# Two transformer layers: differential attention, then sliding-window attention with sinks

A Trainium2 kernel in Tile, and a series of changes to it. Each change is traced through the code, then its result is given.

The kernel keeps the residual `xs` in SBUF and runs differential attention, an FFN, sliding-window attention and a second FFN over 512 tokens in four blocks of 128. Weights and activations are split into a high and a low F32R part (`hi`/`lo`), and `mm3` sums three matmuls into one PSUM bank; `split_evac` uses the scalar and vector engines to evacuate a bank into such a pair. PSUM tiles come from two tags of four banks each, `acc` for the projections and `att` mainly for transposes, scores and attention outputs. Attention outputs wait in `oh`/`ol` tiles until `o_proj`, which stands after all heads in the code, adds them to `xs`. The framework derives every semaphore from the recorded reads and writes of tiles, and a tile waits for a slot of its tag at its first write.

## The inputs

The reference program's inputs, by name, type and shape:

~~~text
x: float32 [1, 512, 1024]
positions: int32 [1, 512]
attn_norm: float32 [2, 1024]
ffn_norm: float32 [2, 1024]
w_gate_up: float32 [2, 1024, 5632]
w_down: float32 [2, 2816, 1024]
da_w_qkv: float32 [1, 1024, 3072]
da_q_norm: float32 [1, 2, 64]
da_k_norm: float32 [1, 2, 64]
da_lambda: float32 [1, 4, 64]
da_subln: float32 [1, 128]
da_w_o: float32 [1, 1024, 1024]
kv_norm: float32 [1024]
w_kv: float32 [1024, 512]
k_norm: float32 [64]
sw_w_q: float32 [1, 1024, 1024]
sw_q_norm: float32 [1, 64]
sw_sinks: float32 [1, 16]
sw_w_o: float32 [1, 1024, 1024]
~~~

## The kernel

This version passes the check below.

~~~python
import math
from contextlib import ExitStack
import concourse.bass as bass
import concourse.tile as tile
from concourse import mybir
from concourse.masks import make_identity
from concourse._compat import with_exitstack
F32 = mybir.dt.float32
F32R = mybir.dt.float32r
I32 = mybir.dt.int32
AF = mybir.ActivationFunctionType
ALU = mybir.AluOpType
AX = mybir.AxisListType
PSUM = bass.MemoryType.PSUM
P = 128
S = 512
NT = S // P
D = 1024
KT = D // P
HD = 64
FFN = 2816
NQ = FFN // 256
EPS = 1e-6
NEG = -1e30
SCALE = 0.125
LAM0 = 0.8 - 0.6 * math.exp(-0.3 * 0)
BOOST = 400
RAWB = 3
HLB = 4
def two_pi_parts():
    rest, parts = 2.0 * math.pi, []
    for _ in range(5):
        e = math.floor(math.log2(rest))
        step = 2.0 ** (e - 7)
        part = math.floor(rest / step) * step
        parts.append(part)
        rest -= part
    parts.append(rest)
    return parts
@with_exitstack
def tile_yoco_hybrid(
    ctx: ExitStack,
    tc: tile.TileContext,
    x_in: bass.AP,
    positions: bass.AP,
    attn_norm: bass.AP,
    ffn_norm: bass.AP,
    w_gate_up: bass.AP,
    w_down: bass.AP,
    da_w_qkv: bass.AP,
    da_q_norm: bass.AP,
    da_k_norm: bass.AP,
    da_lambda: bass.AP,
    da_subln: bass.AP,
    da_w_o: bass.AP,
    kv_norm: bass.AP,
    w_kv: bass.AP,
    k_norm: bass.AP,
    sw_w_q: bass.AP,
    sw_q_norm: bass.AP,
    sw_sinks: bass.AP,
    sw_w_o: bass.AP,
    inv_freq: bass.AP,
    out: bass.AP,
):
    nc = tc.nc
    count = [0]
    def nm(s):
        count[0] += 1
        return f"{s}_{count[0]}"
    cp = ctx.enter_context(tc.tile_pool(name="cp", bufs=1))
    xp = ctx.enter_context(tc.tile_pool(name="xp", bufs=1))
    wp = ctx.enter_context(tc.tile_pool(name="wp", bufs=1))
    sp = ctx.enter_context(tc.tile_pool(name="sp", bufs=1))
    ps = ctx.enter_context(tc.tile_pool(name="ps", bufs=1, space=PSUM))
    def acc(tag="acc"):
        return ps.tile([P, 512], F32, name=nm("acc"), tag=tag, bufs=4)
    def att():
        return ps.tile([P, 512], F32, name=nm("att"), tag="att", bufs=4)
    def small(shape, tag, bufs=4, dt=F32):
        return sp.tile(shape, dt, name=nm(tag), tag=tag, bufs=bufs)
    xs = xp.tile([P, NT, D], F32, name="xs")
    xv = x_in[0].rearrange("(t p) d -> p t d", p=P)
    for t in range(NT):
        eng = nc.sync if t % 2 == 0 else nc.scalar
        eng.dma_start(out=xs[:, t, :], in_=xv[:, t, :])
    grow = wp.tile([25, P], F32, name="grow", tag="raw", bufs=RAWB)
    nc.gpsimd.dma_start(out=grow[0:16, :], in_=attn_norm.rearrange("l (k p) -> (l k) p", p=P))
    nc.gpsimd.dma_start(out=grow[16:24, :], in_=kv_norm.rearrange("(k p) -> k p", p=P))
    nc.gpsimd.dma_start(out=grow[24:25, :], in_=da_subln)
    ident = cp.tile([P, P], F32, name="ident")
    make_identity(nc, ident)
    gps = att()
    nc.tensor.transpose(gps[:, 0:25], grow, ident[0:25, 0:25])
    gT = cp.tile([P, 25], F32, name="gT")
    nc.vector.tensor_copy(gT, gps[:, 0:25])
    gsub = cp.tile([P, 1], F32, name="gsub")
    nc.vector.tensor_scalar(gsub, gT[:, 24:25], 1.0 - LAM0, None, op0=ALU.mult)
    def rsq(dst, v, shape, eng=None):
        eng = eng or nc.vector
        n = shape[1]
        y = small([P, 32], "rsq_y", bufs=2)[:, 0:n]
        w = small([P, 32], "rsq_w", bufs=2)[:, 0:n]
        eng.tensor_scalar(w.bitcast(I32), v.bitcast(I32), 1, None, op0=ALU.logical_shift_right)
        eng.tensor_scalar(y.bitcast(I32), w.bitcast(I32), -1.0, float(0x5F3759DF), op0=ALU.mult, op1=ALU.add)
        for it in range(3):
            eng.tensor_tensor(w, y, y, op=ALU.mult)
            eng.scalar_tensor_tensor(w, w, -0.5, v, op0=ALU.mult, op1=ALU.mult)
            eng.scalar_tensor_tensor(dst if it == 2 else y, w, 1.5, y, op0=ALU.add, op1=ALU.mult)
    def load_w(src, a, b, gains=None, lo_eng=None):
        lo_eng = lo_eng or nc.vector
        with tc.high_priority(offset=BOOST):
            raw = wp.tile([P, a, b], F32, name=nm("raw"), tag="raw", bufs=RAWB)
            nc.sync.dma_start(out=raw, in_=src)
            hi = wp.tile([P, a, b], F32R, name=nm("hi"), tag="hi", bufs=HLB)
            lo = wp.tile([P, a, b], F32R, name=nm("lo"), tag="lo", bufs=HLB)
            if gains is None:
                nc.scalar.copy(hi, raw)
                lo_eng.tensor_tensor(lo, raw, hi.bitcast(F32), op=ALU.subtract)
            else:
                for i in range(a):
                    nc.scalar.activation(hi[:, i, :], raw[:, i, :], AF.Copy, scale=gains[i])
                    lo_eng.scalar_tensor_tensor(
                        lo[:, i, :], raw[:, i, :], gains[i], hi[:, i, :].bitcast(F32),
                        op0=ALU.mult, op1=ALU.subtract,
                    )
        return hi, lo
    def mm3(dst, sh, sl, mh, ml, start, stop):
        nc.tensor.matmul(dst, sh, mh, start=start, stop=False)
        nc.tensor.matmul(dst, sh, ml, start=False, stop=False)
        nc.tensor.matmul(dst, sl, mh, start=False, stop=stop)
    def split_evac(hi, lo, src):
        nc.scalar.copy(hi, src)
        nc.vector.tensor_tensor(lo, src, hi.bitcast(F32), op=ALU.subtract)
    def new_hT():
        hh = xp.tile([P, KT, S], F32R, name=nm("hTh"), tag="hTh", bufs=1)
        hl = xp.tile([P, KT, S], F32R, name=nm("hTl"), tag="hTl", bufs=1)
        return hh, hl
    def transpose_in(hT, src, t, halves=(0, 1)):
        for h in halves:
            pt = att()
            for j in range(4):
                k = 4 * h + j
                nc.tensor.transpose(pt[:, j * P:(j + 1) * P], src[:, k * P:(k + 1) * P], ident)
            sl = (slice(None), slice(4 * h, 4 * h + 4), slice(t * P, (t + 1) * P))
            split_evac(hT[0][sl], hT[1][sl], pt.rearrange("p (j q) -> p j q", q=P))
    def gemm_tok(units, hT, width, kts, per_unit, tag="acc"):
        pts = [acc(tag) for _ in range(NT)]
        for k in range(kts):
            hi, lo = units[k // per_unit]
            for t in range(NT):
                tk = slice(t * P, (t + 1) * P)
                mm3(pts[t][:, 0:width], hT[0][:, k, tk], hT[1][:, k, tk],
                    hi[:, k % per_unit, :], lo[:, k % per_unit, :], k == 0, k == kts - 1)
        return pts
    junk = sp.tile([P, D], F32, name="junk")
    def sumsq(dst, src):
        nc.scalar.activation(junk, src, AF.Square, accum_out=dst)
    hT = new_hT()
    ssx = cp.tile([P, NT], F32, name="ssx")
    rx = cp.tile([P, NT], F32, name="rx")
    rx2 = cp.tile([P, NT], F32, name="rx2")
    def row_stats():
        for t in range(NT):
            sumsq(ssx[:, t:t + 1], xs[:, t, :])
        nc.vector.tensor_scalar(ssx, ssx, 1.0 / D, EPS, op0=ALU.mult, op1=ALU.add)
        rsq(rx, ssx, [P, NT])
        nc.vector.scalar_tensor_tensor(rx2, rx, 1.0 / HD, rx, op0=ALU.mult, op1=ALU.mult)
    for t in range(NT):
        transpose_in(hT, xs[:, t, :], t)
    row_stats()
    ones = cp.tile([P, 2], F32, name="ones")
    nc.gpsimd.memset(ones, 1.0)
    maskD = cp.tile([P, 512], F32, name="maskD")
    nc.gpsimd.memset(maskD, 0.0)
    nc.gpsimd.affine_select(out=maskD[:, 384:512], in_=maskD[:, 384:512], pattern=[[-1, P]],
                            compare_op=ALU.is_ge, fill=NEG, base=0, channel_multiplier=1)
    maskS = cp.tile([P, 256], F32, name="maskS")
    nc.gpsimd.memset(maskS, 0.0)
    nc.gpsimd.affine_select(out=maskS[:, 0:P], in_=maskS[:, 0:P], pattern=[[1, P]],
                            compare_op=ALU.is_gt, fill=NEG, base=0, channel_multiplier=-1)
    nc.gpsimd.affine_select(out=maskS[:, P:256], in_=maskS[:, P:256], pattern=[[-1, P]],
                            compare_op=ALU.is_ge, fill=NEG, base=0, channel_multiplier=1)
    cosd = cp.tile([P, NT, 32], F32, name="cosd")
    sind = cp.tile([P, NT, 32], F32, name="sind")
    Cd = cp.tile([P, NT, 2, P], F32, name="Cd")
    Sd = cp.tile([P, NT, 2, P], F32, name="Sd")
    gsw = cp.tile([P, 2, HD], F32, name="gsw")
    nlam = cp.tile([P, 1], F32, name="nlam")
    sinkb = cp.tile([P, 16], F32, name="sinkb")
    nc.gpsimd.dma_start(out=sinkb, in_=sw_sinks[0].partition_broadcast(P))
    with tc.tile_pool(name="init", bufs=1) as ip:
        posi = ip.tile([P, NT], I32, name="posi")
        nc.gpsimd.dma_start(out=posi, in_=positions.rearrange("o (t p) -> p (o t)", p=P))
        invb = ip.tile([P, 32], F32, name="invb")
        nc.gpsimd.dma_start(out=invb, in_=inv_freq[0].partition_broadcast(P))
        gda = ip.tile([P, 2, P], F32, name="gda")
        nc.gpsimd.dma_start(out=gda[:, 0, :], in_=da_q_norm[0].rearrange("c e -> (c e)").partition_broadcast(P))
        nc.gpsimd.dma_start(out=gda[:, 1, :], in_=da_k_norm[0].rearrange("c e -> (c e)").partition_broadcast(P))
        nc.gpsimd.dma_start(out=gsw[:, 0, :], in_=sw_q_norm[0].partition_broadcast(P))
        nc.gpsimd.dma_start(out=gsw[:, 1, :], in_=k_norm.partition_broadcast(P))
        lamb = ip.tile([P, 4, HD], F32, name="lamb")
        nc.gpsimd.dma_start(out=lamb.rearrange("p a b -> p (a b)"),
                            in_=da_lambda[0].rearrange("a b -> (a b)").partition_broadcast(P))
        posf = ip.tile([P, NT], F32, name="posf")
        nc.vector.tensor_copy(posf, posi)
        ang = ip.tile([P, NT, 32], F32, name="ang")
        nc.vector.tensor_tensor(ang, posf.unsqueeze(2).to_broadcast([P, NT, 32]),
                                invb.unsqueeze(1).to_broadcast([P, NT, 32]), op=ALU.mult)
        magic = 1.5 * 2.0 ** 23
        turns = ip.tile([P, NT, 32], F32, name="turns")
        nc.vector.tensor_scalar(turns, ang, 1.0 / (2.0 * math.pi), magic, op0=ALU.mult, op1=ALU.add)
        nc.vector.tensor_scalar(turns, turns, -magic, None, op0=ALU.add)
        for part in two_pi_parts():
            nc.vector.scalar_tensor_tensor(ang, turns, -part, ang, op0=ALU.mult, op1=ALU.add)
        lim = 3.1415925
        nc.vector.tensor_scalar(ang, ang, lim, -lim, op0=ALU.min, op1=ALU.max)
        nc.scalar.activation(sind, ang, AF.Sin)
        nc.vector.scalar_tensor_tensor(turns, ang, -1.0, ang, op0=ALU.mult, op1=ALU.min)
        nc.vector.tensor_scalar(turns, turns, math.pi / 2, None, op0=ALU.add)
        nc.scalar.activation(cosd, turns, AF.Sin)
        for j in range(2):
            for c in range(4):
                gv = gda[:, j, c * 32:(c + 1) * 32].unsqueeze(1).to_broadcast([P, NT, 32])
                nc.gpsimd.tensor_tensor(Cd[:, :, j, c * 32:(c + 1) * 32], cosd, gv, op=ALU.mult)
                nc.gpsimd.tensor_tensor(Sd[:, :, j, c * 32:(c + 1) * 32], sind, gv, op=ALU.mult)
                if c % 2 == 1:
                    sl = Sd[:, :, j, c * 32:(c + 1) * 32]
                    nc.gpsimd.tensor_scalar(sl, sl, -1.0, None, op0=ALU.mult)
        lprod = ip.tile([P, 2, HD], F32, name="lprod")
        nc.vector.tensor_tensor(lprod, lamb[:, 0::2, :], lamb[:, 1::2, :], op=ALU.mult)
        lsum = ip.tile([P, 2], F32, name="lsum")
        nc.vector.tensor_reduce(out=lsum, in_=lprod, axis=AX.X, op=ALU.add)
        nc.scalar.activation(lsum, lsum, AF.Exp)
        nc.vector.tensor_tensor(nlam, lsum[:, 1:2], lsum[:, 0:1], op=ALU.subtract)
        nc.vector.tensor_scalar(nlam, nlam, -LAM0, None, op0=ALU.add)
    def head_stats(ap, ts, groups):
        n = NT * groups
        ss = small([P, 32], "hss", bufs=2)[:, 0:n].rearrange("p (t g) -> p t g", g=groups)
        for t in range(NT):
            sq = ap.tile([P, 512], F32, name=nm("sq"), tag="u", bufs=3)[:, 0:groups * HD]
            nc.scalar.activation(sq, ts[t], AF.Square)
            nc.vector.tensor_reduce(out=ss[:, t, :], in_=sq.rearrange("p (g e) -> p g e", e=HD), axis=AX.X, op=ALU.add)
        nc.vector.tensor_tensor(ss, ss, rx2.unsqueeze(2).to_broadcast([P, NT, groups]), op=ALU.mult)
        flat = ss.rearrange("p t g -> p (t g)")
        nc.vector.tensor_scalar(flat, flat, EPS, None, op0=ALU.add)
        scl = small([P, 32], "hscl", bufs=2)[:, 0:n]
        rsq(scl, flat, [P, n])
        scl3 = scl.rearrange("p (t g) -> p t g", g=groups)
        nc.vector.tensor_tensor(scl3, scl3, rx.unsqueeze(2).to_broadcast([P, NT, groups]), op=ALU.mult)
        return scl3
    def rope(ap, t, scl, groups, C, Sn, view):
        t3 = t.rearrange("p (g e) -> p g e", e=HD)
        nc.vector.tensor_tensor(t3, t3, scl.unsqueeze(2).to_broadcast([P, groups, HD]), op=ALU.mult)
        u = ap.tile([P, 512], F32, name=nm("u"), tag="u", bufs=3)[:, 0:groups * HD]
        nc.gpsimd.tensor_tensor(view(u), view(t), Sn, op=ALU.mult)
        nc.vector.tensor_tensor(view(t), view(t), C, op=ALU.mult)
        u3 = u.rearrange("p (g e) -> p g e", e=HD)
        tds = []
        for g in range(0, groups, 4):
            td = ap.tile([P, 4, 2, HD], F32, name=nm("td"), tag="td", bufs=3)
            gs = slice(g, g + 4)
            nc.vector.tensor_tensor(td[:, :, 0, 0:32], t3[:, gs, 0:32], u3[:, gs, 32:64], op=ALU.add)
            nc.vector.tensor_tensor(td[:, :, 0, 32:64], t3[:, gs, 32:64], u3[:, gs, 0:32], op=ALU.add)
            nc.scalar.copy(td[:, :, 1, :], td[:, :, 0, :])
            tds.append(td)
        return tds
    def dup_transpose(td, g0):
        pt = att()
        for g in range(4):
            nc.tensor.transpose(pt[:, g * P:(g + 1) * P], td[g0 // 4][:, g].rearrange("p a e -> p (a e)"), ident)
        return pt
    def q_evac(ap, pt):
        qh = ap.tile([P, 512], F32R, name=nm("qh"), tag="qh", bufs=2)
        ql = ap.tile([P, 512], F32R, name=nm("ql"), tag="ql", bufs=2)
        split_evac(qh, ql, pt)
        return qh, ql
    def k_evac(kT, t, pt):
        src = pt.rearrange("p (g q) -> p g q", q=P)
        dst = kT[:, :, t * P:(t + 1) * P]
        nc.scalar.copy(dst, src)
        nc.vector.tensor_tensor(dst[HD:P], src[HD:P], dst[HD:P].bitcast(F32), op=ALU.subtract)
    wq3 = da_w_qkv[0].rearrange("(k p) (s n) -> p k s n", p=P, s=3)
    def da_attention(ap, pair, qk_pts, v_gemm):
        ts = []
        for t in range(NT):
            tt = ap.tile([P, 512], F32, name=nm("t"), tag="t", bufs=4)
            nc.scalar.copy(tt, qk_pts[t])
            ts.append(tt)
        scl = head_stats(ap, ts, 8)
        v_pts = v_gemm()
        vs = []
        for t in range(NT):
            vh = ap.tile([P, 256], F32R, name=nm("vh"), tag="vh", bufs=5)
            vl = ap.tile([P, 256], F32R, name=nm("vl"), tag="vl", bufs=5)
            nc.scalar.activation(vh, v_pts[t][:, 0:256], AF.Copy, scale=rx[:, t:t + 1])
            nc.vector.scalar_tensor_tensor(vl, v_pts[t][:, 0:256], rx[:, t:t + 1], vh.bitcast(F32),
                                           op0=ALU.mult, op1=ALU.subtract)
            vs.append((vh, vl))
        kT = ap.tile([P, 4, S], F32R, name=nm("kT"), tag="kT", bufs=1)
        outs = []
        for hf in range(2):
            aT = []
            for h in range(2):
                aT.append([[ap.tile([P, 2, 256], F32R, name=nm("aT"), tag=f"aT{e}", bufs=4) for _ in range(1 + hf)] for e in range(2)])
            for i in (2 * hf, 2 * hf + 1):
                n = (i + 1) * P
                def view(z):
                    return z.rearrange("p (j h e) -> p j h e", j=2, h=2)
                C = Cd[:, i].unsqueeze(2).to_broadcast([P, 2, 2, P])
                Sn = Sd[:, i].unsqueeze(2).to_broadcast([P, 2, 2, P])
                td = rope(ap, ts[i], scl[:, i, :], 8, C, Sn, view)
                k_evac(kT, i, dup_transpose(td, 4))
                qh, ql = q_evac(ap, dup_transpose(td, 0))
                mx = small([P, 4], "mx")
                sm = small([P, 4], "sm")
                sb = []
                for h in range(2):
                    sh = ap.tile([P, 2, 512], F32, name=nm("s"), tag="s", bufs=3)
                    for c in range(2):
                        g = 2 * h + c
                        pt = att()
                        gq = slice(g * P, (g + 1) * P)
                        nc.tensor.matmul(pt[:, 0:n], qh[:, gq], kT[:, g, 0:n], start=True, stop=False)
                        nc.tensor.matmul(pt[:, 0:n], ql[:, gq], kT[:, g, 0:n], start=False, stop=True)
                        nc.vector.tensor_tensor_reduce(
                            out=sh[:, c, 0:n], in0=pt[:, 0:n], in1=maskD[:, 512 - n:512], scale=1.0, scalar=-3e38,
                            op0=ALU.add, op1=ALU.max, accum_out=mx[:, g:g + 1])
                    sb.append(sh)
                nc.vector.tensor_scalar(mx, mx, -SCALE, None, op0=ALU.mult)
                for h in range(2):
                    for c in range(2):
                        g = 2 * h + c
                        nc.scalar.activation(sb[h][:, c, 0:n], sb[h][:, c, 0:n], AF.Exp, bias=mx[:, g:g + 1],
                                             scale=SCALE, accum_out=sm[:, g:g + 1])
                rs = small([P, 4], "rs")
                nc.vector.reciprocal(rs, sm)
                cl = small([P, 2], "cl")
                nc.vector.tensor_scalar(cl, rs[:, 1::2], nlam, None, op0=ALU.mult)
                for h in range(2):
                    p0, p1 = sb[h][:, 0, 0:n], sb[h][:, 1, 0:n]
                    nc.vector.tensor_scalar(p0, p0, rs[:, 2 * h:2 * h + 1], None, op0=ALU.mult)
                    nc.vector.scalar_tensor_tensor(p0, p1, cl[:, h:h + 1], p0, op0=ALU.mult, op1=ALU.add)
                    pt = att()
                    for j in range(i + 1):
                        nc.tensor.transpose(pt[:, j * P:(j + 1) * P], p0[:, j * P:(j + 1) * P], ident)
                    for jp in range(0, i + 1, 2):
                        w = min(2, i + 1 - jp)
                        sl = (slice(None), slice(0, w), slice((i % 2) * P, (i % 2) * P + P))
                        split_evac(aT[h][0][jp // 2][sl], aT[h][1][jp // 2][sl],
                                   pt[:, jp * P:(jp + w) * P].rearrange("p (j q) -> p j q", q=P))
            po = att()
            for h in range(2):
                nj = 2 + 2 * hf
                for j in range(nj):
                    lo_c = P if j == nj - 1 else 0
                    mm3(po[:, h * 256 + lo_c:(h + 1) * 256],
                        vs[j][0][:, h * P:(h + 1) * P], vs[j][1][:, h * P:(h + 1) * P],
                        aT[h][0][j // 2][:, j % 2, lo_c:256], aT[h][1][j // 2][:, j % 2, lo_c:256], j == 0, j == nj - 1)
            osb = ap.tile([P, 512], F32, name=nm("osb"), tag="osb", bufs=3)
            nc.scalar.copy(osb, po)
            osq = ap.tile([P, 512], F32, name=nm("osq"), tag="osb", bufs=3)
            nc.scalar.activation(osq, osb, AF.Square)
            pss = att()
            for m in range(4):
                nc.tensor.matmul(pss[:, 2 * m:2 * m + 2], osq[:, m * P:(m + 1) * P], ones, start=True, stop=True)
            so = small([P, 4], "so")
            nc.vector.tensor_scalar(so, pss[:, 0:8:2], 1.0 / P, EPS, op0=ALU.mult, op1=ALU.add)
            ro = small([P, 4], "ro")
            rsq(ro, so, [P, 4])
            pb = att()
            for m in range(4):
                nc.tensor.transpose(pb[:, m * P:(m + 1) * P], ro[:, m:m + 1].to_broadcast([P, P]), ident)
            nc.vector.scalar_tensor_tensor(osb, osb, gsub, pb, op0=ALU.mult, op1=ALU.mult)
            oh = ap.tile([P, 2, 256], F32R, name=nm("oh"), tag="oh", bufs=4)
            ol = ap.tile([P, 2, 256], F32R, name=nm("ol"), tag="ol", bufs=4)
            ov = osb.rearrange("p (h q) -> p h q", h=2)
            nc.scalar.copy(oh, ov)
            nc.vector.tensor_tensor(ol, ov, oh.bitcast(F32), op=ALU.subtract)
            outs.append((oh, ol))
        return outs
    def o_proj(w, pieces, k0, nk):
        wv = w.rearrange("(k p) n -> p k n", p=P)
        units = {}
        for j in range(0, nk, 2):
            for n in range(2):
                units[j, n] = load_w(wv[:, k0 + j:k0 + j + 2, n * 512:(n + 1) * 512], 2, 512)
        for t in range(NT):
            for n in range(2):
                pt = acc()
                for j in range(nk):
                    sh, sl = pieces(j, t)
                    hi, lo = units[j - j % 2, n]
                    mm3(pt, sh, sl, hi[:, j % 2, :], lo[:, j % 2, :], j == 0, j == nk - 1)
                xsl = xs[:, t, n * 512:(n + 1) * 512]
                nc.vector.tensor_tensor(xsl, xsl, pt, op=ALU.add)
    with tc.tile_pool(name="da", bufs=1, reuse_waits="tile") as ap:
        g0 = [gT[:, k:k + 1] for k in range(KT)]
        o_all = []
        for pair in range(4):
            cs = slice(pair * 256, (pair + 1) * 256)
            def qk_gemm():
                units = []
                for k in range(0, KT, 2):
                    with tc.high_priority(offset=BOOST):
                        raw = wp.tile([P, 2, 512], F32, name=nm("raw"), tag="raw", bufs=RAWB)
                        for s in range(2):
                            nc.sync.dma_start(out=raw[:, :, s * 256:(s + 1) * 256], in_=wq3[:, k:k + 2, s, cs])
                        hi = wp.tile([P, 2, 512], F32R, name=nm("hi"), tag="hi", bufs=HLB)
                        lo = wp.tile([P, 2, 512], F32R, name=nm("lo"), tag="lo", bufs=HLB)
                        for i in range(2):
                            nc.scalar.activation(hi[:, i, :], raw[:, i, :], AF.Copy, scale=g0[k + i])
                            nc.vector.scalar_tensor_tensor(lo[:, i, :], raw[:, i, :], g0[k + i],
                                                           hi[:, i, :].bitcast(F32), op0=ALU.mult, op1=ALU.subtract)
                    units.append((hi, lo))
                return gemm_tok(units, hT, 512, KT, 2)
            def v_gemm():
                units = [load_w(wq3[:, k:k + 4, 2, cs], 4, 256, g0[k:k + 4]) for k in range(0, KT, 4)]
                return gemm_tok(units, hT, 256, KT, 4)
            o_all.append(da_attention(ap, pair, qk_gemm(), v_gemm))
        for half in range(2):
            def pieces(j, t):
                oh, ol = o_all[2 * half + j // 2][t // 2]
                tk = slice((t % 2) * P, (t % 2) * P + P)
                return oh[:, j % 2, tk], ol[:, j % 2, tk]
            o_proj(da_w_o[0], pieces, 4 * half, 4)
    def ffn(layer, final):
        wu = w_gate_up[layer].rearrange("(k p) n -> p k n", p=P)
        wd = w_down[layer].rearrange("(k p) n -> p k n", p=P)
        with tc.tile_pool(name=f"ffn{layer}", bufs=1, reuse_waits="tile") as fp:
            gb = fp.tile([P, D], F32, name=nm("gb"), tag="gb")
            nc.gpsimd.dma_start(out=gb, in_=ffn_norm[layer].partition_broadcast(P))
            hT = new_hT()
            for t in range(NT):
                ss = small([P, 1], "fss")
                sumsq(ss, xs[:, t, :])
                nc.vector.tensor_scalar(ss, ss, 1.0 / D, EPS, op0=ALU.mult, op1=ALU.add)
                rr = small([P, 1], "frr")
                rsq(rr, ss, [P, 1])
                xn = fp.tile([P, D], F32, name=nm("xn"), tag="xn", bufs=2)
                nc.vector.scalar_tensor_tensor(xn, xs[:, t, :], rr, gb, op0=ALU.mult, op1=ALU.mult)
                transpose_in(hT, xn, t)
            def up_tile(pt, unit, col, c0, c1):
                for k in range(KT):
                    hi, lo = unit[k // 4]
                    cl = slice(col * P, (col + 1) * P)
                    mm3(pt[:, c0:c1], hi[:, k % 4, cl], lo[:, k % 4, cl],
                        hT[0][:, k, c0:c1], hT[1][:, k, c0:c1], k == 0, k == KT - 1)
            def gate(pg, pu):
                sg = fp.tile([P, S], F32, name=nm("sg"), tag="sg", bufs=2)
                nc.scalar.activation(sg, pg, AF.Silu)
                nc.vector.tensor_tensor(sg, sg, pu, op=ALU.mult)
                ah = fp.tile([P, S], F32R, name=nm("ah"), tag="ah", bufs=13)
                al = fp.tile([P, S], F32R, name=nm("al"), tag="al", bufs=13)
                nc.scalar.copy(ah, sg)
                nc.vector.tensor_tensor(al, sg, ah.bitcast(F32), op=ALU.subtract)
                return ah, al
            for part, quads in enumerate((range(0, 6), range(6, NQ))):
                acts = []
                for q in quads:
                    gu = [[load_w(wu[:, k:k + 4, b + q * 256:b + (q + 1) * 256], 4, 256) for k in (0, 4)]
                          for b in (0, FFN)]
                    if q == 0:
                        pts = [acc() for _ in range(4)]
                        for c0 in (0, 256):
                            for m in range(4):
                                up_tile(pts[m], gu[m % 2], m // 2, c0, c0 + 256)
                        for m in range(2):
                            acts.append(gate(pts[2 * m], pts[2 * m + 1]))
                    else:
                        for m in range(2):
                            pg, pu = acc(), acc()
                            up_tile(pg, gu[0], m, 0, S)
                            up_tile(pu, gu[1], m, 0, S)
                            acts.append(gate(pg, pu))
                base = quads[0] * 2
                for n in range(2):
                    ns = slice(n * 512, (n + 1) * 512)
                    units = [load_w(wd[:, base + j:base + j + 2, ns], 2, 512) for j in range(0, len(acts), 2)]
                    pts = [acc("att" if n else "acc") for _ in range(NT)]
                    for j, (ah, al) in enumerate(acts):
                        hi, lo = units[j // 2]
                        for t in range(NT):
                            tk = slice(t * P, (t + 1) * P)
                            mm3(pts[t], ah[:, tk], al[:, tk], hi[:, j % 2, :], lo[:, j % 2, :],
                                j == 0, j == len(acts) - 1)
                    for t in range(NT):
                        xsl = xs[:, t, ns]
                        nc.vector.tensor_tensor(xsl, xsl, pts[t], op=ALU.add)
                        if final and part == 1:
                            nc.sync.dma_start(out=out[0].rearrange("(t p) d -> p t d", p=P)[:, t, ns], in_=xsl)
    ffn(0, False)
    with tc.tile_pool(name="sw", bufs=1, reuse_waits="tile") as ap:
        Cs = ap.tile([P, NT, 2, HD], F32, name="Cs")
        Ss = ap.tile([P, NT, 2, HD], F32, name="Ss")
        for j in range(2):
            for c in range(2):
                gv = gsw[:, j, c * 32:(c + 1) * 32].unsqueeze(1).to_broadcast([P, NT, 32])
                nc.gpsimd.tensor_tensor(Cs[:, :, j, c * 32:(c + 1) * 32], cosd, gv, op=ALU.mult)
                nc.gpsimd.tensor_tensor(Ss[:, :, j, c * 32:(c + 1) * 32], sind, gv, op=ALU.mult)
                if c % 2 == 1:
                    sl = Ss[:, :, j, c * 32:(c + 1) * 32]
                    nc.gpsimd.tensor_scalar(sl, sl, -1.0, None, op0=ALU.mult)
        hT = new_hT()
        for h in range(2):
            for t in range(NT):
                transpose_in(hT, xs[:, t, :], t, (h,))
        row_stats()
        gq = [gT[:, 8 + k:9 + k] for k in range(KT)]
        gkv = [gT[:, 16 + k:17 + k] for k in range(KT)]
        vpad = [ap.tile([P, NT, 9, HD], F32R, name=nm("vpad"), tag=f"vpad{e}") for e in range(2)]
        for e in range(2):
            nc.gpsimd.memset(vpad[e][:, :, 0::2, :].bitcast(F32), 0.0)
        kT = ap.tile([P, 4, S], F32R, name=nm("kT"), tag="kTs")
        def gemm512(wv, c0, gains):
            units = [load_w(wv[:, k:k + 2, c0:c0 + 512], 2, 512, gains[k:k + 2]) for k in range(0, KT, 2)]
            return gemm_tok(units, hT, 512, KT, 2)
        def copy_out(pts, width):
            ts = []
            for t in range(NT):
                tt = ap.tile([P, 512], F32, name=nm("t"), tag="t", bufs=4)[:, 0:width]
                nc.scalar.copy(tt, pts[t][:, 0:width])
                ts.append(tt)
            return ts
        def view(z):
            return z.rearrange("p (g e) -> p g e", e=HD)
        pts = gemm512(w_kv.rearrange("(k p) n -> p k n", p=P), 0, gkv)
        for t in range(NT):
            src = pts[t][:, 256:512].rearrange("p (g e) -> p g e", e=HD)
            dh = vpad[0][:, t, 1::2, :]
            nc.scalar.activation(dh, src, AF.Copy, scale=rx[:, t:t + 1])
            nc.vector.scalar_tensor_tensor(vpad[1][:, t, 1::2, :], src, rx[:, t:t + 1], dh.bitcast(F32),
                                           op0=ALU.mult, op1=ALU.subtract)
        ts = copy_out(pts, 256)
        scl = head_stats(ap, ts, 4)
        for t in range(NT):
            C = Cs[:, t, 1, :].unsqueeze(1).to_broadcast([P, 4, HD])
            Sn = Ss[:, t, 1, :].unsqueeze(1).to_broadcast([P, 4, HD])
            k_evac(kT, t, dup_transpose(rope(ap, ts[t], scl[:, t, :], 4, C, Sn, view), 0))
        wqv = sw_w_q[0].rearrange("(k p) n -> p k n", p=P)
        o_all = {}
        for ch in range(2):
            ts = copy_out(gemm512(wqv, ch * 512, gq), 512)
            scl = head_stats(ap, ts, 8)
            for i in range(NT):
                C = Cs[:, i, 0, :].unsqueeze(1).to_broadcast([P, 8, HD])
                Sn = Ss[:, i, 0, :].unsqueeze(1).to_broadcast([P, 8, HD])
                td = rope(ap, ts[i], scl[:, i, :], 8, C, Sn, view)
                blocks = (i - 1, i) if i else (0,)
                nb = len(blocks)
                n = nb * P
                po = att()
                for kk in range(2):
                    kv = 2 * ch + kk
                    qh, ql = q_evac(ap, dup_transpose(td, 4 * kk))
                    mx = small([P, 4], "mx")
                    sm = small([P, 4], "sm")
                    sb = ap.tile([P, 4, 256], F32, name=nm("s"), tag="s", bufs=3)
                    for pr in range(2):
                        pt = att()
                        for e in range(2):
                            g = 2 * pr + e
                            cs = slice(e * 256, e * 256 + n)
                            gsl = slice(g * P, (g + 1) * P)
                            kap = kT[:, kv, blocks[0] * P:blocks[0] * P + n]
                            nc.tensor.matmul(pt[:, cs], qh[:, gsl], kap, start=True, stop=False)
                            nc.tensor.matmul(pt[:, cs], ql[:, gsl], kap, start=False, stop=True)
                            nc.vector.tensor_tensor_reduce(
                                out=sb[:, g, 0:n], in0=pt[:, cs], in1=maskS[:, 256 - n:256], scale=1.0, scalar=-3e38,
                                op0=ALU.add, op1=ALU.max, accum_out=mx[:, g:g + 1])
                    sk = sinkb[:, 4 * kv:4 * kv + 4]
                    nc.vector.scalar_tensor_tensor(mx, mx, SCALE, sk, op0=ALU.mult, op1=ALU.max)
                    es = small([P, 4], "es")
                    nc.vector.tensor_tensor(es, sk, mx, op=ALU.subtract)
                    nc.vector.tensor_scalar(mx, mx, -1.0, None, op0=ALU.mult)
                    nc.scalar.activation(es, es, AF.Exp)
                    for g in range(4):
                        nc.scalar.activation(sb[:, g, 0:n], sb[:, g, 0:n], AF.Exp, bias=mx[:, g:g + 1], scale=SCALE,
                                             accum_out=sm[:, g:g + 1])
                    nc.vector.tensor_tensor(sm, sm, es, op=ALU.add)
                    rs = small([P, 4], "rs")
                    nc.vector.reciprocal(rs, sm)
                    nc.gpsimd.tensor_tensor(sb[:, :, 0:n], sb[:, :, 0:n], rs.unsqueeze(2).to_broadcast([P, 4, n]), op=ALU.mult)
                    pT = []
                    for b in range(nb):
                        pt = att()
                        for g in range(4):
                            col = (g % 2) * 256 + (g // 2) * P
                            nc.tensor.transpose(pt[:, col:col + P], sb[:, g, b * P:(b + 1) * P], ident)
                        ph = ap.tile([P, 512], F32R, name=nm("ph"), tag="ph", bufs=2)
                        pl = ap.tile([P, 512], F32R, name=nm("pl"), tag="pl", bufs=2)
                        split_evac(ph, pl, pt)
                        pT.append((ph, pl))
                    for b, blk in enumerate(blocks):
                        for e in range(2):
                            c0 = (2 * kv + 1 - e) * HD
                            vf = [vpad[z][:, blk].rearrange("p a e -> p (a e)")[:, c0:c0 + P] for z in range(2)]
                            es_ = slice(e * 256, (e + 1) * 256)
                            mm3(po[:, kk * 256:(kk + 1) * 256], vf[0], vf[1], pT[b][0][:, es_], pT[b][1][:, es_],
                                b == 0 and e == 0, b == nb - 1 and e == 1)
                oh = ap.tile([P, 4, P], F32R, name=nm("oh"), tag="oh", bufs=4)
                ol = ap.tile([P, 4, P], F32R, name=nm("ol"), tag="ol", bufs=4)
                split_evac(oh, ol, po.rearrange("p (h q) -> p h q", q=P))
                o_all[ch, i] = (oh, ol)
        for ch in range(2):
            o_proj(sw_w_o[0], lambda j, t: tuple(z[:, j, :] for z in o_all[ch, t]), 4 * ch, 4)
    ffn(1, True)
_INS = ['x', 'positions', 'attn_norm', 'ffn_norm', 'w_gate_up', 'w_down', 'da_w_qkv', 'da_q_norm', 'da_k_norm',
        'da_lambda', 'da_subln', 'da_w_o', 'kv_norm', 'w_kv', 'k_norm', 'sw_w_q', 'sw_q_norm', 'sw_sinks', 'sw_w_o']
_OUTS = [((1, 512, 1024), 'float32')]
def _inv_freq():
    import numpy as np
    e = np.arange(0, 64, 2, dtype=np.float32) / np.float32(64)
    p = np.array([np.float32(10000.0 ** float(v)) for v in e], np.float32)
    return (np.float32(1.0) / p).reshape(1, 32)
def kernel(**inputs):
    import numpy as _np
    import concourse.bacc as _bacc
    import concourse.tile as _tile
    from concourse import mybir as _mybir
    from concourse.bass_utils import run_bass_kernel_spmd as _run
    nc = _bacc.Bacc("TRN2", target_bir_lowering=False, num_devices=1)
    arrays, args = {}, []
    for name in _INS + ['inv_freq']:
        a = _np.ascontiguousarray(inputs[name] if name in inputs else _inv_freq())
        arrays[f"in_{name}_dram"] = a
        args.append(nc.dram_tensor(f"in_{name}_dram", a.shape, _mybir.dt.from_np(a.dtype), kind="ExternalInput").ap())
    for i, (shape, dtype) in enumerate(_OUTS):
        dt = _mybir.dt.from_np(_np.dtype(dtype))
        args.append(nc.dram_tensor(f"out_{i}_dram", shape, dt, kind="ExternalOutput").ap())
    with _tile.TileContext(nc) as tc:
        tile_yoco_hybrid(tc, *args)
    r = _run(nc, [arrays], core_ids=[0])
    return r.results[0]["out_0_dram"]
~~~

## The check

Each version is built for the chip and then run in the instruction-level simulator with its race detector on. The run must end, and the outputs must be finite and agree with the reference within bounds. A version can fail by a data race (a PSUM bank conflict among them), a semaphore race, a deadlock, NaN or inf, wrong values, a read of memory that it has not written, or a refusal by the build. The simulator fills memory that was never written with NaN and refuses most reads of bytes that still belong to an earlier tile. Tile gives a tile its slot at its first write; tiles of one tag take their slots in the order in which the code first writes them, while other ready work may be reordered; a deadlock over slots is found when the kernel is built.

## Change 1, to the kernel above

~~~diff
--- before.py
+++ after.py
@@ -549,7 +549,6 @@
                 blocks = (i - 1, i) if i else (0,)
                 nb = len(blocks)
                 n = nb * P
-                po = att()
                 for kk in range(2):
                     kv = 2 * ch + kk
                     qh, ql = q_evac(ap, dup_transpose(td, 4 * kk))
@@ -580,7 +579,7 @@
                     nc.vector.tensor_tensor(sm, sm, es, op=ALU.add)
                     rs = small([P, 4], "rs")
                     nc.vector.reciprocal(rs, sm)
-                    nc.gpsimd.tensor_tensor(sb[:, :, 0:n], sb[:, :, 0:n], rs.unsqueeze(2).to_broadcast([P, 4, n]), op=ALU.mult)
+                    nc.vector.tensor_tensor(sb[:, :, 0:n], sb[:, :, 0:n], rs.unsqueeze(2).to_broadcast([P, 4, n]), op=ALU.mult)
                     pT = []
                     for b in range(nb):
                         pt = att()
@@ -591,19 +590,20 @@
                         pl = ap.tile([P, 512], F32R, name=nm("pl"), tag="pl", bufs=2)
                         split_evac(ph, pl, pt)
                         pT.append((ph, pl))
+                    po = att()
                     for b, blk in enumerate(blocks):
                         for e in range(2):
                             c0 = (2 * kv + 1 - e) * HD
                             vf = [vpad[z][:, blk].rearrange("p a e -> p (a e)")[:, c0:c0 + P] for z in range(2)]
                             es_ = slice(e * 256, (e + 1) * 256)
-                            mm3(po[:, kk * 256:(kk + 1) * 256], vf[0], vf[1], pT[b][0][:, es_], pT[b][1][:, es_],
+                            mm3(po[:, 0:256], vf[0], vf[1], pT[b][0][:, es_], pT[b][1][:, es_],
                                 b == 0 and e == 0, b == nb - 1 and e == 1)
-                oh = ap.tile([P, 4, P], F32R, name=nm("oh"), tag="oh", bufs=4)
-                ol = ap.tile([P, 4, P], F32R, name=nm("ol"), tag="ol", bufs=4)
-                split_evac(oh, ol, po.rearrange("p (h q) -> p h q", q=P))
-                o_all[ch, i] = (oh, ol)
+                    oh = ap.tile([P, 2, P], F32R, name=nm("oh"), tag="oh", bufs=8)
+                    ol = ap.tile([P, 2, P], F32R, name=nm("ol"), tag="ol", bufs=8)
+                    split_evac(oh, ol, po[:, 0:256].rearrange("p (h q) -> p h q", q=P))
+                    o_all[kv, i] = (oh, ol)
         for ch in range(2):
-            o_proj(sw_w_o[0], lambda j, t: tuple(z[:, j, :] for z in o_all[ch, t]), 4 * ch, 4)
+            o_proj(sw_w_o[0], lambda j, t: tuple(z[:, j % 2, :] for z in o_all[2 * ch + j // 2, t]), 4 * ch, 4)
     ffn(1, True)
 _INS = ['x', 'positions', 'attn_norm', 'ffn_norm', 'w_gate_up', 'w_down', 'da_w_qkv', 'da_q_norm', 'da_k_norm',
         'da_lambda', 'da_subln', 'da_w_o', 'kv_norm', 'w_kv', 'k_norm', 'sw_w_q', 'sw_q_norm', 'sw_sinks', 'sw_w_o']
~~~

The change gives each `kk` its own `po`, evacuates it into half-size `oh`/`ol` tiles keyed by `kv`, and moves the softmax scaling to the vector engine. Two things are to be checked: whether the `o_proj` lambda picks for each `j` the heads that `wv` expects, and whether eight `oh`/`ol` slots let all sixteen tiles be written without a circular wait.

In `o_proj`, piece `j` meets weight rows of block `k0 + j` with `k0 = 4 * ch`, and each block covers two heads of 64. `dup_transpose(td, 4 * kk)` takes heads `8*ch + 4*kk + g`; `col` puts pair `g // 2` at columns `(g // 2) * P` of its parity's 256, and `c0` puts parity `g % 2` in partition half `g % 2`. Pair `h` of `kk` is therefore block `4*ch + 2*kk + h`, so `j = 2*kk + h`. The lambda reads `o_all[2 * ch + j // 2, t]` at `j % 2`, which is that `kv` and that pair.

Sixteen `oh` tiles share eight slots. `ch=0` writes eight, four `i` by two `kk`, and they stay until `o_proj` for `ch=0` reads them. The first evacuation of `ch=1` waits there, holding only an `att` bank.

That `o_proj` draws `pt` from tag `acc`, behind the `gemm512` tiles of `ch=1`, which `copy_out` empties without any `oh`. Its four `hi`/`lo` units follow that GEMM's four. After `t=0` it releases two `oh` and two `ol` slots, the ones `i=0` needs.

Verdict: it passes the check.

Result: the version passed the check.

## Change 2, on top of change 1

~~~diff
--- before.py
+++ after.py
@@ -74,9 +74,9 @@
     sp = ctx.enter_context(tc.tile_pool(name="sp", bufs=1))
     ps = ctx.enter_context(tc.tile_pool(name="ps", bufs=1, space=PSUM))
     def acc(tag="acc"):
-        return ps.tile([P, 512], F32, name=nm("acc"), tag=tag, bufs=4)
+        return ps.tile([P, 512], F32, name=nm("acc"), tag="bank", bufs=8)
     def att():
-        return ps.tile([P, 512], F32, name=nm("att"), tag="att", bufs=4)
+        return ps.tile([P, 512], F32, name=nm("att"), tag="bank", bufs=8)
     def small(shape, tag, bufs=4, dt=F32):
         return sp.tile(shape, dt, name=nm(tag), tag=tag, bufs=bufs)
     xs = xp.tile([P, NT, D], F32, name="xs")
@@ -549,6 +549,7 @@
                 blocks = (i - 1, i) if i else (0,)
                 nb = len(blocks)
                 n = nb * P
+                po = att()
                 for kk in range(2):
                     kv = 2 * ch + kk
                     qh, ql = q_evac(ap, dup_transpose(td, 4 * kk))
@@ -579,7 +580,7 @@
                     nc.vector.tensor_tensor(sm, sm, es, op=ALU.add)
                     rs = small([P, 4], "rs")
                     nc.vector.reciprocal(rs, sm)
-                    nc.vector.tensor_tensor(sb[:, :, 0:n], sb[:, :, 0:n], rs.unsqueeze(2).to_broadcast([P, 4, n]), op=ALU.mult)
+                    nc.gpsimd.tensor_tensor(sb[:, :, 0:n], sb[:, :, 0:n], rs.unsqueeze(2).to_broadcast([P, 4, n]), op=ALU.mult)
                     pT = []
                     for b in range(nb):
                         pt = att()
@@ -590,7 +591,6 @@
                         pl = ap.tile([P, 512], F32R, name=nm("pl"), tag="pl", bufs=2)
                         split_evac(ph, pl, pt)
                         pT.append((ph, pl))
-                    po = att()
                     for b, blk in enumerate(blocks):
                         for e in range(2):
                             c0 = (2 * kv + 1 - e) * HD
~~~

The change puts all `acc` and `att` tiles under one eight-slot tag `bank`, shares one `po` across both `kk`, and returns the scaling to gpsimd. Two things are to be checked: whether `o_proj`'s `pt` can take a `bank` slot without waiting on tiles that need the `oh`/`ol` slots it frees, and whether `kk=1` overwrites `po[:, 0:256]` only after `split_evac` has read it.

`acc()` and `att()` both return `tag="bank"`, and tiles of one tag are first written in code order. In pool `da` there are eight `oh` tiles on four slots. Pairs 0 and 1 fill them, and their last reader is `o_proj` with `half=0`, placed after pair 3.

`oh` of pair 2, `hf=0`, waits for a slot, so its `osb` stays live, and so does the `osb` of `hf=1`. `osb` of pair 3, `hf=0`, takes the third and last slot of tag `osb`; its `osq`, same tag, gets none. The matmul into `pss` reads `osq`, so that `bank` tile is not first written. `o_proj`'s `pt` stands behind `pss` in `bank` order, so its matmuls cannot start and pairs 0 and 1 keep all four `oh` slots. The circle is closed, however many banks are free.

At the second place the framework orders the `kk=1` matmuls after the reads of `po`. In `sw`, though, those reads wait in `ch=1` for an `o_proj` behind `ch=1`'s banks, a second circle; `da` comes earlier in the code.

Verdict: it deadlocks.

Result: the version deadlocked.

~~~text
DeadlockException: Deadlock detected!
Tile oh_426_2222 (needed by I-2224, InstTensorCopy from kernel.py::378) is waiting for a slot of tag 'oh' of pool 'da' (bufs=4); all of that tag's slots are held by oh_112_760, oh_169_984, oh_269_1491, oh_326_1715.
Tile hi_663_3319 (needed by I-3321, InstTensorCopy from kernel.py::118) is waiting for a slot of tag 'hi' of pool 'wp' (bufs=4); all of that tag's slots are held by hi_643_3183, hi_646_3189, hi_649_3195, hi_652_3201.
Tile raw_671_3335 (needed by I-3336, InstDMACopy from kernel.py::114) is waiting for a slot of tag 'raw' of pool 'wp' (bufs=3); all of that tag's slots are held by raw_662_3317, raw_665_3323, raw_668_3329.
[cut]
~~~

## Change 3, on top of change 1

~~~diff
--- before.py
+++ after.py
@@ -549,6 +549,7 @@
                 blocks = (i - 1, i) if i else (0,)
                 nb = len(blocks)
                 n = nb * P
+                po = att()
                 for kk in range(2):
                     kv = 2 * ch + kk
                     qh, ql = q_evac(ap, dup_transpose(td, 4 * kk))
@@ -579,7 +580,7 @@
                     nc.vector.tensor_tensor(sm, sm, es, op=ALU.add)
                     rs = small([P, 4], "rs")
                     nc.vector.reciprocal(rs, sm)
-                    nc.vector.tensor_tensor(sb[:, :, 0:n], sb[:, :, 0:n], rs.unsqueeze(2).to_broadcast([P, 4, n]), op=ALU.mult)
+                    nc.gpsimd.tensor_tensor(sb[:, :, 0:n], sb[:, :, 0:n], rs.unsqueeze(2).to_broadcast([P, 4, n]), op=ALU.mult)
                     pT = []
                     for b in range(nb):
                         pt = att()
@@ -590,7 +591,6 @@
                         pl = ap.tile([P, 512], F32R, name=nm("pl"), tag="pl", bufs=2)
                         split_evac(ph, pl, pt)
                         pT.append((ph, pl))
-                    po = att()
                     for b, blk in enumerate(blocks):
                         for e in range(2):
                             c0 = (2 * kv + 1 - e) * HD
~~~

The change allocates `po` once per `i`, so both `kk` passes use `po[:, 0:256]` in turn, and returns the softmax scaling to gpsimd. Two things are to be checked: whether the matmuls of `kk=1` write `po` only after the `split_evac` of `kk=0` has read it, and whether four `att` slots suffice while `po` waits for `oh`/`ol` slots that `o_proj` frees.

Both passes write `po[:, 0:256]`, and `split_evac` of `kk=0` reads it through `nc.scalar.copy` and `nc.vector.tensor_tensor`. The framework records these as reads before a write of one tile, so the first matmul of `kk=1` starts after both reads. That matmul has `start` set, which by the Trainium skill's page "PSUM — Partial Sum Buffer" makes it overwrite, so nothing of `kk=0` is added. The gpsimd product touches only `sb` and `rs` in SBUF, and the transposes wait for it.

`ch=0` fills eight `oh` slots. In `ch=1`, `split_evac` of `kk=0` waits for one; `po` keeps its bank, the `kk=1` matmuls queue behind it, and later `po` tiles may fill more of the four `att` slots.

The release does not pass through `att`. `o_proj` for `ch=0` takes `pt` from tag `acc`, after the four `gemm512` tiles of `ch=1`. Those are emptied by `copy_out` into `t` slots that the `rope` calls of `ch=0` free. Its operands are finished `ch=0` tiles and weight units whose `hi`/`lo` slots that GEMM frees, so it runs and `t=0` frees two slots for `i=0`.

Verdict: it passes the check.

Result: the version passed the check.

## Change 4, to the kernel above

~~~diff
--- before.py
+++ after.py
@@ -549,7 +549,6 @@
                 blocks = (i - 1, i) if i else (0,)
                 nb = len(blocks)
                 n = nb * P
-                po = att()
                 for kk in range(2):
                     kv = 2 * ch + kk
                     qh, ql = q_evac(ap, dup_transpose(td, 4 * kk))
@@ -580,7 +579,7 @@
                     nc.vector.tensor_tensor(sm, sm, es, op=ALU.add)
                     rs = small([P, 4], "rs")
                     nc.vector.reciprocal(rs, sm)
-                    nc.gpsimd.tensor_tensor(sb[:, :, 0:n], sb[:, :, 0:n], rs.unsqueeze(2).to_broadcast([P, 4, n]), op=ALU.mult)
+                    nc.vector.tensor_tensor(sb[:, :, 0:n], sb[:, :, 0:n], rs.unsqueeze(2).to_broadcast([P, 4, n]), op=ALU.mult)
                     pT = []
                     for b in range(nb):
                         pt = att()
@@ -591,6 +590,7 @@
                         pl = ap.tile([P, 512], F32R, name=nm("pl"), tag="pl", bufs=2)
                         split_evac(ph, pl, pt)
                         pT.append((ph, pl))
+                    po = att()
                     for b, blk in enumerate(blocks):
                         for e in range(2):
                             c0 = (2 * kv + 1 - e) * HD
~~~

The change moves `po = att()` from above the `kk` loop to just before the value matmuls inside it, and moves the softmax scaling to the vector engine. Two things are to be checked: whether the `po` read by `split_evac` after the loop holds both 256-column halves, and whether the transposes read `sb` only after the `nc.vector.tensor_tensor` by `rs` has finished.

`po = att()` now runs once per `kk`, while `mm3(po[:, kk * 256:(kk + 1) * 256], ...)` still picks its half by `kk`. The first tile receives columns 0:256, the second columns 256:512. `split_evac(oh, ol, po.rearrange("p (h q) -> p h q", q=P))` stands after the loop and reads all 512 columns of the second tile, where no matmul wrote 0:256.

At `ch=0`, `i=0`, the pass `kk=1` writes `att` tiles in this order: the `dup_transpose` result, two scores, one transpose, `po`. Four slots taken in turn put `po` in the bank of the `dup_transpose` result, so the left half still belongs to that tile when `nc.scalar.copy(hi, src)` reads it. The read is refused there. The `kk=0` heads, in a tile that nobody reads, are lost as well; that would show only in the output values, later.

The scaling writes `sb[:, :, 0:n]`, and the transposes read `sb[:, g, b * P:(b + 1) * P]` with `(b + 1) * P` at most `n`. The framework sees the overlap and makes the tensor engine wait for the vector engine, so this place is sound.

Verdict: it reads memory that it has not written, or goes out of bounds.

Result: the version read memory that it had not written, or went out of bounds.

~~~text
RuntimeError: Attempt to read data for psum tensor att_1150_6520 (id: 307) accessed memory that's potentially conflicting with
  - att_1137_6472 (line 79, id: 303)
~~~
